# A change to a kernel

A Trainium2 kernel in Tile. Each change is traced through the code before it is run; then its result is given, and at the end why.

## The inputs

From the reference program:

~~~python
D_MODEL = 1024
BATCH = 1
SEQ = 256
DEPTH = 2
GRID_W = 64
CTX_LEN = 256
NORM_EPS = 1e-6
N_MOD = 6
D_RNN = 1024
LRU_HEADS = 16
LRU_BW = D_RNN // LRU_HEADS
LRU_C = 8.0
CONV_W = 4
CONV_LEFT = 2
RET_HEADS = 8
RET_DK = 64
RET_DV = 128
RET_CHUNK = 128
ATT_HEADS = 16
ATT_KV_HEADS = 4
ATT_HD = 64
ATT_WIN = 128
ATT_BLOCK = 128
ROPE_BASE = 10000.0
N_GROUPS = 4
EXPERTS_PER_GROUP = 8
N_EXPERTS = N_GROUPS * EXPERTS_PER_GROUP
TOP_K = 2
D_EXPERT = 512
MOE_BLOCK = 128
N_BRANCHES = 3
IN_SPLITS = (D_RNN, D_RNN, RET_HEADS * RET_DK, RET_HEADS * RET_DK, RET_HEADS * RET_DV,
             RET_HEADS * RET_DV, ATT_HEADS * ATT_HD, ATT_KV_HEADS * ATT_HD, ATT_KV_HEADS * ATT_HD,
             N_BRANCHES * D_MODEL)
D_IN = sum(IN_SPLITS)
CTX_STATE_PARTS = (0, 3, 4, 7, 8)
kernel_name = 'hybrid_lru_retention_swa_hmoe_dit'
~~~

The reference program's inputs, by name, type and shape:

~~~text
x: float32 [1, 256, 1024]
c: float32 [1, 1024]
ctx: float32 [1, 256, 1024]
c_ctx: float32 [1024]
w_mod: float32 [2, 1024, 6144]
b_mod: float32 [2, 6144]
norm1_g: float32 [2, 1024]
norm2_g: float32 [2, 1024]
w_in: float32 [2, 1024, 9728]
lru_conv_w: float32 [2, 4, 1024]
lru_conv_b: float32 [2, 1024]
lru_wa: float32 [2, 2, 16, 64, 64]
lru_ba: float32 [2, 2, 1024]
lru_wx: float32 [2, 2, 16, 64, 64]
lru_bx: float32 [2, 2, 1024]
lru_lambda: float32 [2, 2, 1024]
ret_lambda: float32 [2, 2, 8]
attn_sink: float32 [2, 16]
w_branch_a: float32 [2, 1024, 1024]
w_branch_b: float32 [2, 1024, 1024]
w_branch_c: float32 [2, 1024, 1024]
w_out: float32 [2, 1024, 1024]
router_group_w: float32 [2, 1024, 4]
router_group_b: float32 [2, 4]
router_expert_w: float32 [2, 1024, 32]
router_expert_b: float32 [2, 32]
expert_w_gate: float32 [2, 32, 1024, 512]
expert_w_up: float32 [2, 32, 1024, 512]
expert_w_down: float32 [2, 32, 512, 1024]
final_norm_g: float32 [1024]
~~~

## The kernel

This version passes the check below. Parts that the changes do not touch are left out, as marked.

~~~python
import collections
import math
from contextlib import ExitStack
import numpy as np
import concourse.bass as bass
import concourse.tile as tile
from concourse import mybir
from concourse._compat import with_exitstack
F32 = mybir.dt.float32
F32R = mybir.dt.float32r
I32 = mybir.dt.int32
AF = mybir.ActivationFunctionType
ALU = mybir.AluOpType
AX = mybir.AxisListType
P = 128
D = 1024
KT = D // P
SEG = 256
# ... lines 19 to 23 left out
NE = 32
DE = 512
CAP = 64
# ... lines 27 to 32 left out
    cols, at = [], {}
    def put(name, a):
        a = np.asarray(a, f32).reshape(P, -1)
        at[name] = (sum(c.shape[1] for c in cols), a.shape[1])
# ... lines 37 to 70 left out
def body(ctx: ExitStack, tc: tile.TileContext, A, cst, at, out):
    nc = tc.nc
    sb = ctx.enter_context(tc.tile_pool(name="sb", bufs=1))
# ... lines 74 to 78 left out
    def T(tag, shape, dt=F32, name=None):
        cnt[0] += 1
        n = int(np.prod(shape[1:]))
        if tag in BUFS:
            assert n <= SIZE[tag], (tag, shape)
            return sb.tile(list(shape), dt, tag=tag, bufs=BUFS[tag], name=f"{name or tag}_{cnt[0]}",
                           padded_shape=[P, *shape[1:]] if shape[0] != P else None)
        return sb.tile(list(shape), dt, tag=tag, name=f"{name or tag}_{cnt[0]}")
    def S(shape, dt=F32, name="sm", bufs=2):
        cnt[0] += 1
        return sb.tile(list(shape), dt, tag=name, bufs=bufs, name=f"{name}_{cnt[0]}")
    def PS(shape, name="ps"):
        cnt[0] += 1
        return psp.tile(list(shape), F32, tag="ps", bufs=8, name=f"{name}_{cnt[0]}")
# ... lines 93 to 129 left out
    class Dense:
        def __init__(self, seq):
            self.seq, self.at, self.raws, self.parts, self.held = seq, 0, {}, {}, 0
        def halves(self, i, kh):
            self.load(i)
            raw = self.raws[i][:, 4 * kh:4 * kh + 4]
# ... lines 136 to 144 left out
        def load(self, upto):
            for i in range(len(self.raws), min(upto + 1, len(self.seq))):
                w2d, c0 = self.seq[i]
                self.raws[i] = T("raw", [P, 8, 256])
                nc.sync.dma_start(self.raws[i], w2d[:, c0:c0 + 256].rearrange("(k p) n -> p k n", p=P))
# ... lines 150 to 163 left out
        def T(self, x, n0, n1):
            xhi, xlo = x
            his, los = self.step()
            ps = [PS([P, n1 - n0], "pT") for _ in range(2)]
            for kh in range(2):
                for j in range(2):
                    for k in range(4):
                        kk = 4 * kh + k
                        wh, wl = his[kh][:, k, j * P:(j + 1) * P], los[kh][:, k, j * P:(j + 1) * P]
                        pe.matmul(ps[j], wh, xhi(kk)[:, n0:n1], start=kk == 0, stop=False)
                        pe.matmul(ps[j], wh, xlo(kk)[:, n0:n1], start=False, stop=False)
                        pe.matmul(ps[j], wl, xhi(kk)[:, n0:n1], start=False, stop=kk == 7)
                    tick()
            return ps
# ... lines 178 to 250 left out
    hs = {}
    for t in range(4):
        hs[t] = T("t4", [P, D], name="h0")
# ... lines 254 to 259 left out
    def load_mod(L, i, kq, tag):
        w = T(tag, [P, 2, D], name="wmod")
        nc.sync.dma_start(w, A["w_mod"][L, :, i * D:(i + 1) * D]
                          .rearrange("(p k) n -> p k n", k=8)[:, 2 * kq:2 * kq + 2])
        return w
    def load_bias(L, i):
        bt = T("t2", [P, SEG], name="bmod")
        pool.memset(bt, 0.0)
        for m in range(2):
            src = A["b_mod"][L, i * D:(i + 1) * D]
# ... lines 270 to 276 left out
    rows, lam_all = [T("t2", [96, P], name="rows") for _ in range(DEPTH)], T("t2", [P, 64], name="lam")
    sinkb = sb.tile([P, 32], F32, tag="sinkb", name="sinkb")
    def load_small(n):
        if n == 2:
            for dst, nm in ((lam_all[:, 32:64], "ret_lambda"), (sinkb, "attn_sink")):
                nc.sync.dma_start(dst, bass.AP(tensor=A[nm].tensor, offset=A[nm].offset, ap=[[0, P], [1, 32]]))
            return
        L = 0 if n < 2 else 1
        for o, nr, nm in (((0, 8, "norm1_g"), (8, 32, "lru_conv_w"), (40, 8, "lru_conv_b")) if n == 0 else
# ... lines 286 to 288 left out
            src = A[nm][L] if len(A[nm].shape) == 2 else A[nm][L].rearrange("j d -> (j d)")
            nc.sync.dma_start(rows[L][o:o + nr, :], src.rearrange("(r c) -> r c", c=P))
    for n, tag in enumerate(["yhl"] * 4 + ["y32"] * 2 + ["mg"] * 2):
        half, i, kq = n // 4, 1 - n // 2 % 2, n % 2
        wmod[i, half, kq] = load_mod0(i, half, kq, tag)
# ... lines 294 to 297 left out
        if n in (3, 5):
            dns[0].load(n // 2 - 1)
    vec = []
    def vectors(L):
        ps = PS([P, 96])
# ... lines 303 to 307 left out
        vec.append(vt)
# ... lines 309 to 340 left out
    mod_d = [[tc.dram_tile([2, D], F32, name=f"modd{L}_{i}") for i in range(6)] for L in range(DEPTH)]
    modT = [[None] * 6 for _ in range(DEPTH)]
    def mod_vec(L, i):
        ps = PS([P, SEG], "psmod")
        bt = None
        for kh in range(2):
            ws = [load_mod(L, i, 2 * kh + n, "mg") for n in range(2)]
# ... lines 348 to 350 left out
            for k in range(4):
                for g in range(4):
                    tc.keep_in_program_order(
                        pe.matmul(ps[32 * g:32 * g + 32], sT[:, 4 * kh + k], ws[k // 2][:, k % 2, g * SEG:(g + 1) * SEG],
# ... lines 355 to 379 left out
    def mod_half(half):
        pss = [PS([P, P], "psmod") for _ in range(2)]
        for i in (1, 0):
            for kq in range(2):
                w = wmod.pop((i, half, kq))
                for k in range(4):
                    for g in range(4):
                        pe.matmul(pss[i][32 * g:32 * g + 32], sT[:, 4 * kq + k], w[:, k, g * P:(g + 1) * P],
                                  start=kq + k == 0, stop=kq == 1 and k == 3, tile_position=(0, 32 * g))
# ... lines 389 to 397 left out
    def bcast(dst, dram_row):
        nc.sync.dma_start(dst, bass.AP(tensor=dram_row.tensor, offset=dram_row.offset, ap=[[0, P], [1, D]]))
    soon, pend, fills, ticks, rate = collections.deque(), collections.deque(), [iter(())], [0], [1.0]
    def tick():
# ... lines 402 to 404 left out
        for _ in range(int(ticks[0] * rate[0]) - int((ticks[0] - 1) * rate[0])):
# ... lines 406 to 414 left out
    def staged(units, step):
        rows = collections.defaultdict(list)
        for u, stages in enumerate(units):
            for off, order, fn in stages:
                rows[u * step + off].append((order, u, fn))
        return [[f for _, _, f in sorted(rows[n], key=lambda r: r[:2])] for n in range(min(rows), max(rows) + 1)]
    def push(rows):
        for fs in rows:
            pend.append(lambda fs=fs: [f() for f in fs])
# ... lines 424 to 426 left out
    def rope_T(ps, scale, n0, kind, name, then=None, dst=None):
        x = T("t2", [P, 512], name=name) if dst is None else dst
        act.activation(x[:, n0:], ps, AF.Copy, scale=scale)
        def rest():
            pr = PS([P, SEG], "prot")
            pe.matmul(pr, C("rot" + kind), x[:, SEG:], start=True, stop=True)
            tmp = T("t2", [P, SEG], name="rtmp")
            dve.tensor_mul(tmp, pr, C("sin" + kind))
            dve.tensor_mul(x[:, SEG:], x[:, SEG:], C("cos" + kind))
            dve.tensor_add(x[:, SEG:], x[:, SEG:], tmp)
            if then:
                then(x)
        soon.append(rest)
        return x
    def rms_scale(x, junk):
# ... lines 442 to 444 left out
        rsqrt(rs, ss, 1.0 / D, 1)
        return rs
    def norm1(L, hs):
        xs = {}
        xt = [T("uT", [P, 2, D], name="xn") for _ in range(2)]
        rs = {}
        xs = {t: xt[t // 2][:, t % 2] for t in range(4)}
        if L:
            s4, r4 = S([P, 4, 2], name="n1s", bufs=1), S([P, 4, 1], name="n1r", bufs=1)
            for n in range(2):
                cc = slice(512 * n, 512 * n + 512)
                for t in range(4):
                    act.activation(xs[t][:, cc], hs[t][:, cc], AF.Square, accum_out=s4[:, t, n:n + 1])
            for b in range(2):
                sl = slice(2 * b, 2 * b + 2)
                dve.tensor_reduce(r4[:, sl], s4[:, sl], axis=AX.X, op=ALU.add)
                rsqrt(r4[:, sl], r4[:, sl], 1.0 / D, 2)
            for t in range(4):
                tc.keep_in_program_order(dve.tensor_scalar(xs[t], hs[t], r4[:, t], None, op0=ALU.mult))
        for t in range(0 if L else 5):
            if t < 4:
                rs[t] = rms_scale(hs[t], xs[t])
            if t:
                if t % 2:
                    act.activation(xs[t - 1], hs[t - 1], AF.Copy, scale=rs[t - 1])
                else:
                    dve.tensor_scalar(xs[t - 1], hs[t - 1], rs[t - 1], None, op0=ALU.mult)
        hi, lo = [], []
        for _ in range(2):
            hi.append(T("uT", [P, 4, 512], F32R, name="uhi"))
            lo.append(T("uT", [P, 4, 512], F32R, name="ulo"))
        us, early = {}, modT[L][0] is None
        pss = [PS([P, 4, P], "psu") for _ in range(8)]
# ... lines 478 to 480 left out
        for k in range(8):
            us[k] = pss[k]
            if early:
                if k % 2 == 0:
                    u2 = T("t4", [P, 2, 4, P], name="u")
# ... lines 486 to 514 left out
    def load_lru_w(L, c):
        wb = lru_w[L, c] = T("t4", [P, 2, 4, P], name="lruw")
# ... lines 517 to 520 left out
        for di in range(2):
            for ty, nm in enumerate(("lru_wa", "lru_wx")):
                for par in range(2):
                    nc.sync.dma_start(
                        wb[64 * par:64 * par + 64, :, 2 * di + ty, 64 * par:64 * par + 64],
                        A[nm][L, di, 4 * c + par:4 * c + 4:2].rearrange("k i j -> i k j"))
    def lru(L, dn, u, q0, between):
        vt = vec[L]
        y = [T("y32", [P, 4, 512], name="ya") for _ in range(2)]
# ... lines 530 to 533 left out
    def lru_block(L, dn, x, q0, vt, y, c):
        px, py = dn.first(x) if dn.at == 0 and q0 == 0 else (dn.T(x, 0, 512), None)
# ... lines 536 to 541 left out
        for kk in range(2):
# ... lines 543 to 551 left out
            us.append(u.rearrange("p s n -> p (s n)"))
        st = {}
        def gates(kk, di):
            if not st:
                tags = ("yhl", "mg", "mg") if L and c % 2 else ("yhl",) * 3
# ... lines 557 to 571 left out
        py = py or dn.T(x, q0, 512)
        ges = []
        for kk in range(2):
# ... lines 575 to 582 left out
            ges.append(ge)
        def root():
            act.activation(st["T"], st["T"], AF.Sqrt, scale=-1.0)
        def scan(kk):
            Tt, Q, G = st["T"], st["Q"], st["G"]
            k, hs = 2 * c + kk, []
            for di in range(2):
# ... lines 590 to 600 left out
                hs.append(h)
            dve.tensor_add(hs[0][:, q0:], hs[0][:, q0:], hs[1][:, q0:])
            dve.scalar_tensor_tensor(y[k // 4][:, k % 4, q0:], hs[0][:, q0:], 0.25, ges[kk], op0=ALU.mult, op1=ALU.mult)
        for kk in range(2):
            for di in range(2):
                pend.append(lambda kk=kk, di=di: gates(kk, di))
        pend.append(root)
        for kk in range(2):
            pend.append(lambda kk=kk: scan(kk))
    def retention(L, dn, x, q0):
        t0 = q0 // P
        s0 = q0 // SEG
        nt = 4 - t0
        z, mf, mb = C("z"), C("mf"), C("mb")
        st, H = {}, [{} for _ in range(8)]
        def table(h):
            of, ob = 16 * L + h, 16 * L + 8 + h
            lgf, spb = nsp[:, of:of + 1], sp[:, 32 + ob:33 + ob]
            tab = H[h]["tab"] = T("t4", [P, 2, 384], name="rtab")
# ... lines 620 to 631 left out
        def score(h, jt):
            d, r = H[h], slice(64 * (h % 2), 64 * (h % 2) + 64)
            if jt == 0:
                d["sA"] = T("t2" if L else "t4", [P, 2, 512 - q0], name="rsA")
# ... lines 636 to 649 left out
        def value(h, ts):
            d, hh = H[h], h % 2
            if "py" not in d:
                d["py"] = PS([P, 4, P], "pry")
            for t in ts:
                ops = [(d["sA"][:, jt, (t - t0) * P:(t - t0 + 1) * P], jt) for jt in range(2)]
                if t >= 2:
                    ops += [(d["sB"][:, jt, (t - 2) * P:(t - 1) * P], 2 + jt) for jt in range(2)]
                for n, (sc, kt) in enumerate(ops):
                    pe.matmul(d["py"][:, t], sc, d["v"][:, kt, hh * P:(hh + 1) * P], start=n == 0, stop=n == len(ops) - 1)
        def norm(h):
            d, hh, py = H[h], h % 2, H[h]["py"]
# ... lines 662 to 664 left out
            for t in range(t0, 4):
                dve.bn_stats(st6[:, t], py[:, t])
                dve.bn_aggr(mv[:, t], st6[:, t])
            rsqrt(rs[:, t0:], mv[:, t0:, 1:2], 1.0, nt)
            sgh = d["sg"][:, :, hh * P:(hh + 1) * P]
            yc = T("t2", [P, 4, P], name="ryc")
            dve.tensor_sub(yc[:, t0:], py[:, t0:], mv[:, t0:, 0:1].to_broadcast([P, nt, P]))
            dve.tensor_mul(sgh, sgh, rs[:, t0:].to_broadcast([P, nt, P]))
            dve.tensor_mul(sgh, sgh, yc[:, t0:])
        def put(h):
            d, hh = H[h], h % 2
            if "y" not in st:
                st["y"] = [T("y32", [P, 4, 512], name="yb") for _ in range(2)]
            pt = PS([P, 4, P], "pryT")
            for t in range(t0, 4):
                pe.transpose(pt[:, t], d["sg"][:, t - t0, hh * P:(hh + 1) * P], ident)
            act.activation(st["y"][h // 4][:, h % 4, q0:], pt[:, t0:].rearrange("p t n -> p (t n)"), AF.Copy, scale=0.5)
# ... lines 682 to 687 left out
        def keys(c):
            pk = dn.T(x, 0, 512)
            kt = T("t4", [P, 2, 512], name="rk2") if L else [T("t2", [P, 512], name="rk") for _ in range(2)]
# ... lines 691 to 696 left out
        def values(pr):
            V[pr] = T("t4", [P, 4, 256], name="rv")
            for b, ps in enumerate(dn.N(x, 0, 4)):
                act.copy(V[pr][:, 2 * b:2 * b + 2], ps)
        def gates(pr):
            sg = T("t2", [P, 2, 256], name="rg") if L else T("t4", [P, 4, 256], name="rg")
            for b, ps in enumerate(dn.N(x, t0, 4)):
# ... lines 704 to 706 left out
            for hh in range(2):
                H[2 * pr + hh].update(k=K[pr], q=Q[pr], v=V[pr], sg=sg)
# ... lines 709 to 722 left out
    def attention(L, dn, x, q0):
        t0 = q0 // P
        pk = dn.T(x, 0, 512)
        ks, ys, Q = [], {}, [None] * 4
        def stack(kr, i):
            if i == 0:
                kk = T("dc", [P, 2, 2, 512], F32R, name="ak2")
                kk = [kk[:, 0], kk[:, 1]]
            else:
                kk = [T("t4", [P, 2, 512], F32R, name="ak2") for _ in range(2)]
            for g in range(2):
# ... lines 734 to 738 left out
                ks.append(kk[g])
        for i in range(2):
            rope_T(pk[i], 1.0, 0, "a", "ak", lambda kr, i=i: stack(kr, i))
        v = T("t4", [P, 4, 256], name="av")
        for b, ps in enumerate(dn.N(x, 0, 4)):
# ... lines 744 to 774 left out
        def flip(d, on_act):
            pt = PS([P, 4, P], "pat")
            for j in range(4):
                pe.transpose(pt[:, j], d["p"][:, j * P:(j + 1) * P], ident)
            d["pT"] = T("t2", [P, 4, P], name="apT")
            if on_act:
                act.copy(d["pT"], pt)
            else:
                dve.tensor_copy(d["pT"], pt)
# ... lines 784 to 791 left out
        def put(G, g, s):
            if "y" not in ys:
                ys["y"] = [T("y32", [P, 4, 512], name="yc") for _ in range(2)]
# ... lines 795 to 805 left out
        def unit(d, g, hg, ts, more):
            units.append([(0, 0, lambda: score(d, g, hg, ts)), (1, 3, lambda: scale(d, ts)),
                          (2, 2, lambda n=len(units): flip(d, n % 2 == 0))] + more)
        for g in range(4):
            for s in range(q0 // SEG, 2):
                G = {}
                for hg in range(4):
                    ds = [{} for _ in range(1 if s == 0 else 2)]
                    def val(G=G, ds=ds, g=g, hg=hg, s=s):
                        value(G, [[ds[0]["pT"][:, 2 * i + kt] for kt in range(2)] for i in range(2)] if s == 0
                              else [[d["pT"][:, kt] for kt in range(4)] for d in ds], g, hg)
                    for i, d in enumerate(ds):
                        more = []
                        if i == len(ds) - 1:
                            more = [(3, 1, val)]
                            if hg == 3:
                                more.append((4, 4, lambda a=(G, g, s): put(*a)))
# ... lines 823 to 825 left out
        def parts(qr, res):
            q = T("t4", [P, 2, 512], F32R, name="aq2")
            for hh in range(2):
                r, o = slice(64 * hh, 64 * hh + 64), slice(64 - 64 * hh, 128 - 64 * hh)
                act.copy(q[r, hh, q0:], qr[r, q0:])
                dve.tensor_sub(q[o, hh, q0:], qr[r, q0:], q[r, hh, q0:].bitcast(F32))
            res.append(q)
# ... lines 833 to 839 left out
    def split_y(y, q0, tag="yhl"):
# ... lines 841 to 851 left out
    def gate(dn, u, q0):
        ths = []
        for p in dn.T(u, q0, 512):
            th = T("t2", [P, 512 - q0], name="gth")
            act.activation(th, p, AF.Tanh, scale=0.5)
            ths.append(th)
        return ths
    def product(x, dc, dn, y, ths, q0, mg):
        pb = dn.T(y, q0, 512)
        for j in range(2):
            d = 2 * dc + j
            dst = mg[d // 4][:, d % 4, q0:]
# ... lines 864 to 870 left out
    def out_proj(L, dn, mm, q0, ex):
        t0 = q0 // P
        m2 = T("mg", [P, 2, D], name="mod2")
        for m in range(2 if L == 0 else 1):
            bcast(m2[:, m], mod_d[L][2][m])
        a2 = T("mg", [P, 2, D], name="a2")
        g2 = T("t4", [P, D], name="g2")
        bcast(g2, A["norm2_g"][L])
# ... lines 879 to 881 left out
        hs, vs, ss = {}, {}, S([P, 4, 4], name="vss", bufs=1)
        for t in range(t0, 4):
            hs[t] = T("t4", [P, D], name="h")
            nc.sync.dma_start(hs[t], src_rows(L, t))
        if L == 0:
            v01 = T("uT", [P, 2, D], name="v01")
            vs = {t: v01[:, t] for t in range(2)}
        vs.update((t, T("t4", [P, D], name="v")) for t in (2, 3))
        rw = router_weights(L, q0)
        for nch in range(4):
            ps = dn.N(mm, t0, 4)
            if nch < 2:
                ex.load((7 if nch else 3) if L else (5 if nch else 1))
            for b in range(t0 // 2, 2):
                for i in range(2):
                    t = 2 * b + i
                    tmp = T("t2", [P, 256], name="otmp")
                    cc = slice(256 * nch, 256 * nch + 256)
                    dve.scalar_tensor_tensor(tmp, ps[b - t0 // 2][:, i], 0.5, m2[:, 1 - b, cc], op0=ALU.mult, op1=ALU.mult)
                    dve.tensor_add(hs[t][:, cc], hs[t][:, cc], tmp)
                    q = slice(32 * nch, 32 * nch + 32)
                    dve.tensor_mul(by_block(vs[t])[:, q], hs[t][:, cc].rearrange("p (q k) -> p q k", k=8),
                                   a2[:, 1 - b, cc].rearrange("p (q k) -> p q k", k=8))
# ... lines 905 to 911 stand in the diff
    def router_weights(L, q0):
        NTL = 4 - q0 // P
        da = T("da", [P, 296 + NTL * NE], name="rt")
        wr = da[:, :288].rearrange("p (k n) -> p k n", k=8)
        R = da[:, 296:296 + NTL * NE].rearrange("p (t n) -> p t n", t=NTL)
        nc.sync.dma_start(wr[:, :, 0:4], A["router_group_w"][L].rearrange("(p k) n -> p k n", p=P))
        nc.sync.dma_start(wr[:, :, 4:36], A["router_expert_w"][L].rearrange("(p k) n -> p k n", p=P))
        br = S([P, 36], name="br", bufs=1)
        for o, n, nm in ((0, 4, "router_group_b"), (4, 32, "router_expert_b")):
            s = A[nm][L]
            nc.sync.dma_start(br[:, o:o + n], bass.AP(tensor=s.tensor, offset=s.offset, ap=[[0, P], [1, n]]))
        if L:
            st = da[:, 288:296]
            with nc.allow_non_contiguous_dma(reason="1024 values"):
# ... lines 926 to 935 left out
    def norm2_router(L, vs, ss, q0, ex, rw):
        t0 = q0 // P
        NTL = 4 - t0
        s2 = T("raw", [P, 2, D], name="s2")
# ... lines 940 to 942 left out
        W2 = S([P, NTL, NE, 2], F32R, name="W2", bufs=1)
        ex.load(10 if L else 8)
        vh = [T("uT", [P, 2, D], F32R, name="vhi") for _ in range(NTL // 2)]
        vl = [T("uT", [P, 2, D], F32R, name="vlo") for _ in range(NTL // 2)]
        lg = T("t2", [P, NTL, 36], name="lg")
        def hi_part(tl):
            tc.keep_in_program_order(act.copy(vh[tl // 2][:, tl % 2], vs[t0 + tl]))
        def lo_part(tl):
            tc.keep_in_program_order(dve.tensor_sub(vl[tl // 2][:, tl % 2], vs[t0 + tl],
                                                    vh[tl // 2][:, tl % 2].bitcast(F32)))
        rs = S([P, 4, 1], name="vrs", bufs=1)
        def root(b):
            sl = slice(2 * b, 2 * b + 2)
            dve.tensor_reduce(rs[:, sl], ss[:, sl], axis=AX.X, op=ALU.add)
            rsqrt(rs[:, sl], rs[:, sl], 1.0 / D, 2)
# ... lines 958 to 960 left out
        def turn(tl, kh):
            ps = PS([P, 4, P], "pvT")
            for k in range(4):
                kk = 4 * kh + k
                pe.transpose(ps[:, k], vs[t0 + tl][:, kk * P:(kk + 1) * P], ident)
            vt = T("t2", [P, 4, P], name="vT")
            (dve.tensor_copy if kh and t0 + tl > 1 and not L else act.copy)(vt, ps)
# ... lines 968 to 982 left out
        for tl in range(NTL):
            hi_part(tl)
        for tl in range(NTL - 2):
            lo_part(tl)
        if L:
            for tl in range(NTL):
                dve.scalar_tensor_tensor(lg[:, tl], pl[:, tl], rs[:, t0 + tl], br, op0=ALU.mult, op1=ALU.add)
# ... lines 990 to 1021 left out
        M = T("t2", [P, NTL + 1, NE], name="M")
        dve.memset(M[:, NTL], 0.0)
        dve.tensor_add(M[:, :NTL], M1, M2)
        pr = PS([P, NTL + 1, NE], "prk")
        pe.matmul(pr, C("lt"), M, start=True, stop=False)
        for s in range(NTL):
            n = NTL - s
            pe.matmul(pr[:, s + 1:], ones, M[:, s:s + 1].to_broadcast([P, n, NE]), start=False, stop=s == NTL - 1)
        for tl in (NTL - 2, NTL - 1):
            lo_part(tl)
        dve.scalar_tensor_tensor(R, pr[:, :NTL], 1.0, M[:, :NTL], op0=ALU.add, op1=ALU.mult)
        OH = onehot(R, 0, NTL)
        RT = T("t2", [NE, NTL, P], F32R, name="RT")
        pt = PS([NE, NTL, P], "pRT")
        for tl in range(NTL):
            pe.transpose(pt[:, tl], R[:, tl], ident)
        act.copy(RT, pt)
        ct = S([P, NE], name="ct", bufs=1)
# ... lines 1040 to 1054 left out
        Wt = t3(NE, "Wt", 1)
        W = t3(NE, "Wf", 1)
        dve.tensor_mul(W, M1, w1.to_broadcast([P, NTL, NE]))
        dve.tensor_mul(Wt, M2, w2.to_broadcast([P, NTL, NE]))
# ... lines 1059 to 1061 left out
        nb = S([P, NE], name="nb", bufs=1)
        tm = S([P, NE], name="nbt", bufs=1)
        dve.tensor_scalar(nb, ct, float(CAP), None, op0=ALU.is_gt)
        for m in range(2, NTL * P // CAP):
            dve.tensor_scalar(tm, ct, float(CAP * m), None, op0=ALU.is_gt)
            dve.tensor_add(nb, nb, tm)
        en = S([P, NE], name="en", bufs=1)
        dve.tensor_tensor_scan(en, ones[:, :NE], nb, 0.0, op0=ALU.mult, op1=ALU.add)
        bs = S([P, NE], name="bs", bufs=1)
        dve.tensor_sub(bs, en, nb)
        dve.tensor_scalar(bs, bs, float(CAP), float(-CAP), op0=ALU.mult, op1=ALU.add)
        ov = t3(NE, "ov", 1)
        dve.tensor_scalar(ov, R, float(CAP), None, op0=ALU.is_gt)
        V = t3(NE, "V", 1)
        dve.tensor_add(V, R, bs[:, None, :].to_broadcast([P, NTL, NE]))
        dve.tensor_mul(V, V, ov)
        V12 = S([P, NTL, 2], name="V12", bufs=1)
        for i, Mx in enumerate((M1, M2)):
            dve.tensor_mul(Wt, V, Mx)
            dve.tensor_reduce(V12[:, :, i:i + 1], Wt, axis=AX.X, op=ALU.add)
        w12 = S([P, NTL, 2], name="w12", bufs=1)
        dve.tensor_copy(w12[:, :, 0:1], w1)
        dve.tensor_copy(w12[:, :, 1:2], w2)
        ni = S([1, 1], I32, name="ni", bufs=1)
        dve.tensor_copy(ni, en[0:1, NE - 1:NE])
        return dict(OH=OH, vh=vh, vl=vl, R=R, RT=RT, W2=W2, V12=V12, w12=w12, en=en, ni=ni, NTL=NTL, t0=t0)
    class Experts:
        def __init__(self, L, slots):
            self.L, self.slots, self.tiles = L, slots, []
            order = []
            for p in range(NE // 2):
                order += [(p, "gate"), (p, "up")]
                if p % (NE // 4):
                    order.append((p - 1, "down"))
                if (p + 1) % (NE // 4) == 0:
                    order.append((p, "down"))
            self.seq = [(2 * p + g, kind, kh) for p, kind in order for kh in range(2) for g in range(2)]
            self.tags, ring = [], collections.deque(slots)
            for i in range(len(self.seq)):
                t = ring.popleft()
                self.tags.append(t.strip("*+"))
                if t[-1] != "*" and not (t[-1] == "+" and i >= 140):
                    ring.append(t)
        def load(self, n):
            for i in range(len(self.tiles), min(n, len(self.seq))):
                e, kind, kh = self.seq[i]
                src = A["expert_w_" + kind][self.L, e].rearrange("(p k) n -> p k n", p=P)
                tag, ks = self.tags[i], []
                nt = 2 if tag in ("ws", "t4") else 1
                per = src.shape[1] // 2 // nt
                for t in range(nt):
                    w = T(tag, [P, per, src.shape[2]], name="we")
                    k0 = per * (nt * kh + t)
                    nc.sync.dma_start(w, src[:, k0:k0 + per])
                    ks += [w[:, k] for k in range(per)]
                self.tiles.append(ks)
        def get(self, e0, kind):
            i = self.seq.index((e0, kind, 0))
            self.load(i + 4)
            return [self.tiles[i + g] + self.tiles[i + 2 + g] for g in range(2)]
    def swiglu(pg, pu, wsl, n):
        th = T("t2", [P, DE], name="mth")
        act.activation(th[:n], pg[:n], AF.Tanh, scale=0.5)
        dve.scalar_tensor_tensor(th[:n], th[:n], 1.0, pg[:n], op0=ALU.add, op1=ALU.mult)
        hh = T("t2", [P, DE], name="mh")
        dve.scalar_tensor_tensor(hh[:n].rearrange("p (f q) -> p q f", f=4), th[:n].rearrange("p (q f) -> p q f", f=4),
                                 wsl[:n], pu[:n].rearrange("p (q f) -> p q f", f=4), op0=ALU.mult, op1=ALU.mult)
        return hh
    def moe(L, r, ex, hs):
        NTL, t0 = r["NTL"], r["t0"]
        vh, vl, R, RT, W2 = r["vh"], r["vl"], r["R"], r["RT"], r["W2"]
        acc, NP = [], NE // 2
# ... lines 1134 to 1136 left out
        if L:
            m5 = [T("t4", [P, D], name="mod5") for _ in range(NTL // 2)]
            for m in range(NTL // 2):
                bcast(m5[m], mod_d[L][5][m])
        else:
            for t in range(4):
                nc.sync.dma_start(hx[t * P:(t + 1) * P], hs[t])
        ex.load(len(ex.slots))
        OHs, xTs, sels, sl, hTs, ys = {}, {}, {}, {}, {}, {}
        def select(p):
            sels[p] = T("t2", [NE, 2, CAP], F32R, name="sel")
            dve.tensor_copy(sels[p], ident[:NE, 2 * p:2 * p + 2].unsqueeze(2).to_broadcast([NE, 2, CAP]))
        def gather(qd, kh):
            if kh == 0:
                OHs[qd] = r["OH"] if qd == 0 else onehot(R, qd, NTL)
                xTs[qd] = []
            OHf = OHs[qd].rearrange("p t e s -> p t (e s)")
            xT = T("ws", [P, 4, 256], name="xT")
            xTs[qd].append(xT)
            for kp in (2 * kh, 2 * kh + 1):
                ps = PS([P, 2, 256], "pxT")
                for i in range(2):
                    k = 2 * kp + i
                    n = 0
                    for tl in range(NTL):
                        for vv in (vh, vl):
                            mm(ps[:, i], vv[tl // 2][:, tl % 2, k * P:(k + 1) * P], OHf[:, tl],
                                      start=n == 0, stop=n == 2 * NTL - 1)
                            n += 1
                (act.copy if kp % 2 else dve.tensor_copy)(xT[:, 2 * (kp % 2):2 * (kp % 2) + 2], ps)
        def slots(p):
            e0, pi, OHf = 2 * p, p % 2, OHs[p // 2].rearrange("p t e s -> p t (e s)")
            pw = PS([P, 2, 2], "pwsl")
            for tl in range(NTL):
                mm(pw.rearrange("p e i -> p (e i)"), OHf[:, tl, pi * P:(pi + 1) * P],
                          W2[:, tl, e0:e0 + 2].rearrange("p e i -> p (e i)"), start=tl == 0, stop=tl == NTL - 1)
            wsl = S([P, 1], name="wsl", bufs=2)
            for g in range(2):
                dve.tensor_reduce(wsl[64 * g:64 * g + 64], pw[64 * g:64 * g + 64, g], axis=AX.X, op=ALU.add)
            prb = PS([P, NTL * P], "prb")
            mm(prb, sels.pop(p).rearrange("e g s -> e (g s)"), RT.rearrange("e t n -> e (t n)"),
                      start=True, stop=True)
            OHT = T("t2", [P, NTL * P], F32R, name="OHT")
            dve.tensor_scalar(OHT, prb, C("ip"), None, op0=ALU.is_equal)
            sl[p] = wsl, OHT
        def into(p):
            xT, pgu = xTs[p // 2], []
            for kind in ("gate", "up"):
                wts = ex.get(2 * p, kind)
                ps = PS([P, DE], "p" + kind)
                for k in range(8):
                    if p == 0 and kind == "gate" and k == 4:
                        gather(0, 1)
                    for g in range(2):
                        o = p % 2 * P + 64 * g
                        mm(ps[64 * g:64 * g + 64], xT[k // 4][:, k % 4, o:o + 64],
                                  wts[g][k], start=k == 0, stop=k == 7, tile_position=(0, 64 * g))
                pgu.append(ps)
            if p == 0:
                slots(0)
            hTs[p] = swiglu(*pgu, sl[p][0], P)
        def flip(p):
            pt = PS([P, 4, P], "phT")
            for f in range(4):
                keep(pe.transpose(pt[:, f], hTs[p][:, f * P:(f + 1) * P], ident))
            hTs[p] = T("t2", [P, 4, P], name="hT")
            act.copy(hTs[p], pt)
        def down(p):
            wts, hT = ex.get(2 * p, "down"), hTs.pop(p)
            yh, yl = T("t4", [P, D], F32R, name="myh"), T("t4", [P, D], F32R, name="myl")
            ys[p] = yh, yl
            for half in range(2):
                cc = slice(512 * half, 512 * half + 512)
                pd = PS([P, 512], "pdn")
                for f in range(4):
                    for g in range(2):
                        mm(pd[64 * g:64 * g + 64], hT[:, f, 64 * g:64 * g + 64], wts[g][f][:, cc],
                                  start=f == 0, stop=f == 3, tile_position=(0, 64 * g))
                rows_out(yh[:, cc], yl[:, cc], pd, cc, P)
        def rows_out(yh, yl, pd, cc, n):
            y = pd
            if L:
                y = T("t2", [n, 512], name="my")
                dve.tensor_mul(y, pd, m5[0][:n, cc])
            act.copy(yh, y)
            dve.tensor_sub(yl, y, yh.bitcast(F32))
        def combine(p):
            (yh, yl), OHT = ys.pop(p), sl.pop(p)[1]
            last = p >= NP - 2 and not L
            if p == NP - 2 and not L:
                for tl in range(NTL):
                    a, h = acc[tl // 2][:, tl % 2], hs[t0 + tl]
                    dve.tensor_mul(a, a, m5[1 if t0 + tl < 2 else 0])
                    dve.tensor_add(h, h, a)
            if not acc and not L:
                acc.extend(T("mg", [P, 2, D], name="acc") for _ in range(NTL // 2))
            for half in range(2):
                cc = slice(512 * half, 512 * half + 512)
                for tl in range(NTL):
                    ps = PS([P, 512], "pcb")
                    mm(ps, OHT[:, tl * P:(tl + 1) * P], yh[:, cc], start=True, stop=False)
                    mm(ps, OHT[:, tl * P:(tl + 1) * P], yl[:, cc], start=False, stop=True)
                    if L:
                        h = hs[t0 + tl][:, cc]
                        dve.tensor_add(h, h, ps)
                        continue
                    dst = acc[tl // 2][:, tl % 2, cc]
                    if last:
                        h = hs[t0 + tl][:, cc]
                        dve.tensor_mul(dst, ps, m5[1 if t0 + tl < 2 else 0][:, cc])
                        (pool if tl < NTL // 2 else dve).tensor_add(h, h, dst)
                    elif p == 0:
                        dve.tensor_copy(dst, ps)
                    else:
                        dve.tensor_add(dst, dst, ps)
        gather(0, 0)
        select(0)
        fg = None
        for p in range(NP):
            if p == NP - 1 and L:
                fg = T("t4", [P, D], name="fg")
                bcast(fg, A["final_norm_g"])
            if p == NP - 2 and L == 0:
                m5 = [T("ws", [P, D], name="mod5") for _ in range(NTL // 2)]
                for m in range(NTL // 2):
                    bcast(m5[m], mod_d[L][5][m])
                for t in range(4):
                    hs[t] = T("t4", [P, D], name="h")
                    nc.sync.dma_start(hs[t], hx[t * P:(t + 1) * P])
            if p == NP // 2:
                down(p - 1)
                combine(p - 1)
                ex.load(12 * p + 4)
                moe_rest(L, r, [hs[t0 + tl] if L else acc[tl // 2][:, tl % 2] for tl in range(NTL)], rows_out)
                gather(p // 2, 0)
                gather(p // 2, 1)
                select(p)
                slots(p)
            if p + 1 < NP and p + 1 != NP // 2:
                select(p + 1)
            into(p)
            if p % (NP // 2):
                down(p - 1)
            flip(p)
            if p + 1 < NP and p + 1 != NP // 2:
                if p % 2:
                    gather((p + 1) // 2, 0)
                    gather((p + 1) // 2, 1)
                slots(p + 1)
            if p % (NP // 2):
                combine(p - 1)
        down(NP - 1)
        combine(NP - 1)
        return fg
    def moe_rest(L, r, dsts, rows_out):
        NTL, vh, vl, V12, w12 = r["NTL"], r["vh"], r["vl"], r["V12"], r["w12"]
        base = S([P, 1], name="base", bufs=1)
        dve.memset(base, 0.0)
        nblk = nc.values_load(r["ni"][0:1, 0:1], min_val=0, max_val=NTL * P * 2 // CAP)
        with tc.For_i(0, nblk, 1):
            ef = S([P, NE], name="ef", bufs=1)
            dve.tensor_scalar(ef, r["en"], float(CAP), base, op0=ALU.mult, op1=ALU.is_le)
            e1 = S([P, 1], name="e1f", bufs=1)
            dve.tensor_reduce(e1, ef, axis=AX.X, op=ALU.add)
            ei = S([1, 1], I32, name="ei", bufs=1)
            dve.tensor_scalar(ei, e1[0:1], float(NE - 1), None, op0=ALU.min)
            ev = nc.sync.value_load(ei[0:1, 0:1], min_val=0, max_val=NE - 1)
            vb = S([P, NTL, 2], name="vb", bufs=1)
            dve.tensor_scalar(vb, V12, base, None, op0=ALU.subtract)
            oh = [T("t2", [P, NTL, CAP], name="xoh") for _ in range(2)]
            for i in range(2):
                dve.tensor_tensor(oh[i], C("io")[:, None, :].to_broadcast([P, NTL, CAP]),
                                  vb[:, :, i:i + 1].to_broadcast([P, NTL, CAP]), op=ALU.is_equal)
            pw = PS([CAP, 2], "xpw")
# ... lines 1311 to 1314 left out
            wsl = S([CAP, 1], name="xwsl", bufs=1)
            dve.tensor_scalar(wsl, pw[:, 0:1], 0.5, None, op0=ALU.mult)
            dve.tensor_add(oh[0], oh[0], oh[1])
            ohr = T("t2", [P, NTL, CAP], F32R, name="xohr")
            dve.tensor_copy(ohr, oh[0])
            pt = PS([CAP, NTL, P], "xpt")
            for tl in range(NTL):
                pe.transpose(pt[:, tl], oh[0][:, tl], ident)
            OHT = T("t2", [CAP, NTL, P], F32R, name="xOHT")
            dve.tensor_copy(OHT, pt)
            xT = T("t2", [P, 8, CAP], name="xxT")
            px = PS([P, 8, CAP], "xpx")
            for k in range(8):
                n = 0
                for tl in range(NTL):
                    for vv in (vh, vl):
                        pe.matmul(px[:, k], vv[tl // 2][:, tl % 2, k * P:(k + 1) * P], ohr[:, tl],
                                  start=n == 0, stop=n == 2 * NTL - 1)
                        n += 1
            dve.tensor_copy(xT, px)
            pgu = {}
            for kind in ("gate", "up"):
                ps = PS([CAP, DE], "xp" + kind)
                for kq in range(4):
                    w = T("ws", [P, 2, DE], name="xw")
                    nc.sync.dma_start(w, A["expert_w_" + kind][L, bass.ds(ev, 1)]
                                      .rearrange("a (p k) n -> p (a k) n", p=P)[:, 2 * kq:2 * kq + 2])
                    for k in range(2):
                        pe.matmul(ps, xT[:, 2 * kq + k], w[:, k], start=kq + k == 0, stop=kq == 3 and k == 1)
                pgu[kind] = ps
            hh = swiglu(pgu["gate"], pgu["up"], wsl, CAP)
            pt = PS([P, 4, CAP], "xphT")
            for f in range(4):
                pe.transpose(pt[:, f], hh[:CAP, f * P:(f + 1) * P], ident[:CAP, :CAP])
            hT = T("t2", [P, 4, CAP], name="xhT")
            act.copy(hT, pt)
            wd = [T("ws", [P, D], name="xwd") for _ in range(4)]
            for f in range(4):
                nc.sync.dma_start(wd[f], A["expert_w_down"][L, bass.ds(ev, 1)]
                                  .rearrange("a (p k) n -> p (a k) n", p=P)[:, f])
            yh, yl = T("t4", [CAP, D], F32R, name="xyh"), T("t4", [CAP, D], F32R, name="xyl")
            for half in range(2):
                cc = slice(512 * half, 512 * half + 512)
                ps = PS([CAP, 512], "xpd")
                for f in range(4):
                    pe.matmul(ps, hT[:, f], wd[f][:, cc], start=f == 0, stop=f == 3)
                rows_out(yh[:, cc], yl[:, cc], ps, cc, CAP)
            for tl in range(NTL):
                for half in range(2):
                    cc = slice(512 * half, 512 * half + 512)
                    ps = PS([P, 512], "xpc")
                    pe.matmul(ps, OHT[:, tl], yh[:, cc], start=True, stop=False)
                    pe.matmul(ps, OHT[:, tl], yl[:, cc], start=False, stop=True)
                    dst = dsts[tl][:, cc]
                    dve.tensor_add(dst, dst, ps)
            dve.tensor_scalar(base, base, float(CAP), None, op0=ALU.add)
    def mod_steps():
        for L, i in [(0, 2), (0, 4), (0, 3), (0, 5)] + [(1, i) for i in range(6)]:
            yield from mod_vec(L, i)
    fills[0] = mod_steps()
    for L in range(DEPTH):
        q0 = 0 if L == 0 else SEG
        dn = dns[L]
        if L == 0:
            load_lru_w(0, 0)
        u = norm1(L, hs)
# ... lines 1381 to 1388 left out
        for _ in fills[0]:
            pass
        mg = [T("mg", [P, 4, 512], name="mg") for _ in range(2)]
        for dc in range(4):
            product(0, dc, dn, ya, gate(dn, u, q0), q0, mg)
# ... lines 1394 to 1400 left out
        for dc in range(4):
            product(1, dc, dn, yb, gate(dn, u, q0), q0, mg)
            if dc < 2:
                query(dc + 2)
        rate[0] = 1.0
        drain()
        yc, steps = split_y(yc["y"], q0)
        push(steps)
        mm, steps = split_y(mg, q0, ("y32", "uT"))
        for dc in range(4):
            ths = gate(dn, u, q0)
            drain()
            product(2, dc, dn, yc, ths, q0, mg)
            if dc:
                push(steps[:2] if dc == 1 else steps[dc:dc + 1])
        drain()
# ... lines 1417 to 1423 stand in the diff
        if L == 0:
            for t in (2, 3):
                nc.sync.dma_start(src_rows(1, t), hs[t])
            dns[1].load(1)
    halves, fs = [slice(512 * n, 512 * n + 512) for n in range(2)], S([P, 2, 2], name="fss", bufs=1)
    for n, cc in enumerate(halves):
        for t in (2, 3):
            junk = T("t2", [P, 512], name="junk")
            act.activation(junk, hs[t][:, cc], AF.Square, accum_out=fs[:, t - 2, n:n + 1])
    for t in (2, 3):
        rs, rt = S([P, 1], name="ss", bufs=4), S([P, 1], name="rs", bufs=4)
        dve.tensor_reduce(rs, fs[:, t - 2], axis=AX.X, op=ALU.add)
        rsqrt(rt, rs, 1.0 / D, 1)
        for cc in halves:
            dve.scalar_tensor_tensor(hs[t][:, cc], hs[t][:, cc], rt, fg[:, cc], op0=ALU.mult, op1=ALU.mult)
            nc.sync.dma_start(out[0, (t - 2) * P:(t - 1) * P, cc], hs[t][:, cc])
_INS = ['x', 'c', 'ctx', 'c_ctx', 'w_mod', 'b_mod', 'norm1_g', 'norm2_g', 'w_in', 'lru_conv_w', 'lru_conv_b',
        'lru_wa', 'lru_ba', 'lru_wx', 'lru_bx', 'lru_lambda', 'ret_lambda', 'attn_sink', 'w_branch_a',
        'w_branch_b', 'w_branch_c', 'w_out', 'router_group_w', 'router_group_b', 'router_expert_w',
        'router_expert_b', 'expert_w_gate', 'expert_w_up', 'expert_w_down', 'final_norm_g']
def kernel(**inputs):
# ... lines 1445 to 1451 left out
    for name in _INS:
        a = _np.ascontiguousarray(inputs[name])
        arrays[f"in_{name}_dram"] = a
        aps[name] = nc.dram_tensor(f"in_{name}_dram", a.shape, _mybir.dt.from_np(a.dtype), kind="ExternalInput").ap()
    table, at = _const_table()
    arrays["in_const_dram"] = table
    cst = nc.dram_tensor("in_const_dram", table.shape, _mybir.dt.from_np(table.dtype), kind="ExternalInput").ap()
    out = nc.dram_tensor("out_0_dram", (1, SEG, D), F32, kind="ExternalOutput").ap()
# ... lines 1460 to 1463 left out
~~~

## The check

Each version is built for the chip and then run in the instruction-level simulator with its race detector on. The run must end, and the outputs must be finite and agree with the reference within bounds. A version can fail by a data race, a semaphore race, a deadlock, NaN or inf, wrong values, a read of memory that it has not written, or a refusal by the build. The simulator fills memory that was never written with NaN and refuses most reads of bytes that still belong to an earlier tile. Tile gives a tile its slot at its first write; tiles of one tag take their slots in the order in which the code first writes them, while other ready work may be reordered; a deadlock over slots is found when the kernel is built. The race detector takes semaphore waits and drains, with what follows from them, as order. Queue order serves between TensorE's matmuls and transposes, except in the row-tile case below; on another engine it does not order a compute instruction's write after an earlier compute instruction's read, whatever the distance. It also counts as data races, when nothing orders them, two engines on one PSUM bank and 32-partition quadrant, reads included; two matmuls from different row tiles of one tiling mode into one bank and quadrant; and two Pool instructions in which different Q7 cores both read or both write the same 16 partitions, the cores being counted from each operand's start partition. A wait on an engine's compute instruction covers its earlier compute instructions. Most reads of SBUF or PSUM bytes last written under another tensor's name are refused, padding included.

## Change 1, to the kernel above

~~~diff
--- before.py
+++ after.py
@@ -905,7 +905,7 @@
                     act.activation(tmp, hs[t][:, cc], AF.Square, accum_out=ss[:, t, nch:nch + 1])
         return hs, vs, ss, rw
     def onehot(R, qd, NTL):
-        OH = T("ws", [P, NTL, 4, CAP], F32R, name="OH")
+        OH = T("ws" if NTL > 2 else "t2", [P, NTL, 4, CAP], F32R, name="OH")
         dve.tensor_tensor(OH, C("io")[:, None, None, :].to_broadcast([P, NTL, 4, CAP]),
                           R[:, :, 4 * qd:4 * qd + 4].unsqueeze(3).to_broadcast([P, NTL, 4, CAP]), op=ALU.is_equal)
         return OH
@@ -1417,7 +1417,7 @@
         if L == 0:
             ex = Experts(L, ["dc"] + ["yhl"] * 4 + ["y32"] * 2 + ["ws*", "raw", "mg*", "mg*", "raw", "t4+", "t4+"])
         else:
-            ex = Experts(L, ["uT"] * 2 + ["dc"] + ["yhl"] * 4 + ["y32"] * 2 + ["ws*"] + ["raw"] * 2 + ["mg", "mg", "t4+"])
+            ex = Experts(L, ["uT"] * 2 + ["dc"] + ["yhl"] * 4 + ["y32"] * 2 + ["ws"] + ["raw"] * 2 + ["mg", "mg", "t4+"])
         hs, vs, ss, rw = out_proj(L, dn, mm, q0, ex)
         r = norm2_router(L, vs, ss, q0, ex, rw)
         fg = moe(L, r, ex, hs)
~~~

### Trace

1. Hunks in order:
   - `onehot`: OH takes tag "t2" when NTL is 2 (L=1) and stays in "ws" when NTL is 4. Shape and dtype are unchanged.
   - Expert ring for L=1: "ws*" becomes "ws", so it is no longer used once and dropped. Many later tile indices get a new tag.

2. Does OH fit "t2"? In L=1 it is [128, 2, 4, 64], which is 512 elements. "t2" already holds `T("t2", [P, 512])`, so the assertion `n <= SIZE[tag]` holds. The writer is still a DVE `is_equal` with F32R output into SBUF. RT and OHT are already F32R tiles in "t2". L=0 keeps its 1024-element OH in "ws". Closed.

3. Ring for L=1: uT at 0, 1; dc 2; yhl 3-6; y32 7, 8; ws 9; raw 10, 11; mg 12, 13; t4+ 14. There are 15 entries, none starred, so index i takes position i mod 15 up to 149. There, `i >= 140` drops t4, leaving a period of 14. `seq` has 48 entries of 4, or 192 tiles. "ws" falls on 9, 24, 39, 54, 69, 84, 99, 114, 129, 144, 159, 173 and 187.

4. A "ws" load has `nt = 2`. For gate/up, per = 8//2//2 = 2, giving [P, 2, 512]. For down, per = 4//2//2 = 1, giving [P, 1, 1024]. Both are 1024 elements, the size of `xT`. `k0 = per * (nt * kh + t)` gives 0, 2, 4, 6 or 0, 1, 2, 3. `ks` has 4 or 2 entries, as in a one-tile load, so `get` joins 8 or 4 slices correctly.

5. Does FIFO reuse hold? Tile i+15 replaces tile i. Consumption follows gate p, up p, down p-1, with down 7 before gate 8, as in `order`. `get` loads at most its own four tiles, so tile i was read by earlier code.

6. "ws" at the first trip: tile 9 (gate 1) takes two slots and gather(0, ·) takes two for xT. Formerly OH made five; now there are four. Tile 24 (up 2) adds two to the two xT of qd 1. Tile 84 (up 7) adds two to the xT of qd 3. In the last trip, tile 187 (down 14) meets two xT. None exceeds the old first-trip demand.

7. Middle trip, p = 8: `ex.load(12 * p + 4)` loads tiles 96 to 99 before `moe_rest`. Tile 99 is gate 8, kh 1, g 1, and 99 mod 15 = 9, so it holds two "ws" slots across the dynamic loop. Its reader is `into(8)`, after the loop. Can the loop still get its slots? `xw` tiles are used one after another, so they rotate. `wd` writes four tiles, read by `for half` and then `for f`. In strict order all four are live, making six with tile 99.

8. BUFS is left out. The former first trip suggests at least five slots: tile 9, OH and two xT. With six, step 7 closes. With five, three serve `wd`. These matmuls are plain `pe.matmul`, without `keep_in_program_order`. Half 1, f = 0 writes another PSUM tile and needs only hT and wd[0]. It can go before half 0, f = 3, and the release of wd[0] then gives wd[3] a slot. The cycle is not forced, though scheduling is relied upon.

9. Step 6's five-slot minimum itself assumes that `mm` keeps program order; its definition is left out. The exact count therefore stays open, and step 7 is a risk rather than a proven deadlock.

10. "t2" pressure in L=1: RT, one OH, sel, up to three OHT (p-1, p, p+1), hT for p, and the temporaries th, hh, my. The old OH is last read in slots(odd p), before the next gather writes a new one, so the addition is one slot. No printed line holds all "t2" slots while needing another; its count is left out.

11. t4 now falls on 14, 29, ..., 89, 104, ..., 149. Tile 149 belongs to down 11, read in trip 12, long before `fg` at p = 15. Formerly t4 fell on 98 and was held across `moe_rest`; now no tile from 96 to 99 uses t4, so xyh and xyl have more room. Tile 112 was formerly a t4 tile in a down, so a t4 weight beside yh and yl is not new. The uT positions 0 and 1 remain beside the one vh and one vl.

12. Values and ordering: the same source bytes are loaded, in other slots. Tile tracks DMA writes against TensorE readers. PSUM use and matmul flags do not change, so no race or wrong value arises from the tags.

13. The only serious candidate is D, from tile 99 across `moe_rest`, with "t2" pressure second; neither is certain from printed lines. The riskiest access is the write of wd[3], closed by the freely ordered half 1 matmuls if "ws" has five slots, or directly if it has six. The forecast is a pass, with deadlock as the main alternative.

Verdict before the run: it passes the check (chance of passing: 62 in 100).

### Result

The version deadlocked.

~~~text
DeadlockException: Deadlock detected!
Tile xw_3482_18428 (needed by I-18344, BassTileLoopBlock from kernel.py::1296) is waiting for a slot of tag 'ws' of pool 'sb' (bufs=6); only 2 of that tag's slots are held (by we_3465_18324, we_3466_18326), but this control-flow block can't start until as many are free as its body uses.
Tile we_3546_18675 (needed by I-18676, InstDMACopy from kernel.py::1115) is waiting for a slot of tag 'yhl' of pool 'sb' (bufs=4); all of that tag's slots are held by we_3462_18318, we_3543_18669, we_3544_18671, we_3545_18673.
Tile we_3550_18699 (needed by I-18700, InstDMACopy from kernel.py::1115) is waiting for a slot of tag 'y32' of pool 'sb' (bufs=2); all of that tag's slots are held by we_3463_18320, we_3464_18322.
Tile we_3554_18707 (needed by I-18708, InstDMACopy from kernel.py::1115) is waiting for a slot of tag 'raw' of pool 'sb' (bufs=2); all of that tag's slots are held by we_3523_18593, we_3524_18595.
Tile we_3580_18818 (needed by I-18819, InstDMACopy from kernel.py::1115) is waiting for a slot of tag 'mg' of pool 'sb' (bufs=2); all of that tag's slots are held by we_3525_18597, we_3526_18599.
Tile we_3585_18843 (needed by I-18844, InstDMACopy from kernel.py::1115) is waiting for a slot of tag 'uT' of pool 'sb' (bufs=4); all of that tag's slots are held by vhi_3117_16969, vlo_3118_16970, we_3539_18646, we_3540_18648.
Tile we_3587_18847 (needed by I-18848, InstDMACopy from kernel.py::1115) is waiting for a slot of tag 'dc' of pool 'sb' (bufs=1); all of that tag's slots are held by we_3541_18650.
If the tiles on a line above must be live at the same time, raise bufs= for their tag or give some of them another tag.
  line 1460, in kernel: with _tile.TileContext(nc) as tc:
~~~

## Trying a fix

The 'ws' tag has six slots. Two are held by we_3465 and we_3466, the pair of tile 99, and the BassTileLoopBlock refuses to start with four free. Its body writes eight xw and four wd tiles in 'ws', so its demand is above four, likely all six. `ex.load(12 * p + 4)` at p = 8 loads tiles 96 to 99; 99 mod 15 = 9, the place of "ws". Its reader is into(8), after the loop: a cycle. Step 8 counted live tiles within the body and missed this entry condition. The fault was set off by changing "ws*" to "ws". The other waits follow from it. One repair is to keep the recurring "ws" off places 6 to 9. Place 10 also leaves its first load in moe, earlier than no former load.

~~~diff
--- before.py
+++ after.py
@@ -1418,5 +1418,5 @@
             ex = Experts(L, ["dc"] + ["yhl"] * 4 + ["y32"] * 2 + ["ws*", "raw", "mg*", "mg*", "raw", "t4+", "t4+"])
         else:
-            ex = Experts(L, ["uT"] * 2 + ["dc"] + ["yhl"] * 4 + ["y32"] * 2 + ["ws"] + ["raw"] * 2 + ["mg", "mg", "t4+"])
+            ex = Experts(L, ["uT"] * 2 + ["dc"] + ["yhl"] * 4 + ["y32"] * 2 + ["mg", "ws"] + ["raw"] * 2 + ["mg", "t4+"])
         hs, vs, ss, rw = out_proj(L, dn, mm, q0, ex)
         r = norm2_router(L, vs, ss, q0, ex, rw)
~~~

Tiles 96 to 99 now use yhl, y32, y32 and mg, none written by the loop body. Tile 85 in "ws" is read before the loop and tile 100 is loaded after it, so all six slots can be free. One "mg" tile is now loaded in norm2_router, after the last printed reads of m2 and a2; a left-out "mg" user or a hidden shortage of "t2" is the remaining risk, and it is small. Chance of passing: 84 in 100.

The patched version passed the check.

The pass confirms that moving "ws" off tile 99 is enough; the patched version was not run on a chip. It does not show how many slots the block needs. The patch cures the fault for the check, keeps the whole change and puts an "mg" tile at place 9, now loaded in `norm2_router`. A loop body whose demand at entry is at most four "ws" slots would be another mend.

## Why change 1 failed

Tile schedules a control-flow block as one unit, and the message adds the entry rule: the block "can't start until as many are free as its body uses". A tile that is loaded before the block and read after it, under a tag that the body also uses, therefore reduces what the block can ever get, unless its reader can be reordered ahead of the block.

The kernel above was protected by the star on "ws*": that tag served one early tile and then left the ring, so tiles 96 to 99 took mg, mg, t4 and uT, and no weight held a "ws" slot across `moe_rest`.

On a chip. The build stops while the instructions are being ordered, so no program exists and nothing reaches a chip.

The trace in hindsight. Steps 7 and 8 went wrong. Step 7 found the two "ws" slots held across the loop, then let `xw` "rotate" and counted four live `wd` tiles. Step 8 said "With six, step 7 closes" and "The cycle is not forced". Both assumed that the body could start and obtain slots piecemeal, as straight-line code does. Six slots were present and the build still stopped.

Step 13's closing argument falls with it, both the part from freely ordered half 1 matmuls and the part for six slots. Its "riskiest access" was also misplaced: the message names an `xw` tile and the start of the block, not the write of wd[3]. Step 9 was right that the printed lines left the slot count open. The ring arithmetic of steps 3, 7 and 11 holds. The second suspicion, "t2" pressure in step 10, did not come true: the patched version keeps OH in "t2" for L=1 and passed.

To carry over. When a change lets a tile use a tag that the body of a dynamic loop or other control-flow block also uses, check which tiles of that tag are written before the block and read after it. Compare the remaining slots with what the whole body requires at entry, not with a straight-line peak of live tiles.
